# A change to a kernel

A Trainium2 kernel in raw Bass. Each change is traced through the code before it is run; then its result is given, and at the end why.

## The inputs

From the reference program:

~~~python
D_MODEL = 1024
BATCH = 1
SEQ = 1024
DEPTH = 1
PLE_DIM = 256
MIX_WIDTH = D_MODEL
POOL_WIDTH = MIX_WIDTH // 2
POOL_WINDOWS = (2, 4, 8, 16)
N_POOL_GROUPS = len(POOL_WINDOWS)
POOL_GROUP = POOL_WIDTH // N_POOL_GROUPS
HEAD_DIM = 64
ATTN_WIDTH = MIX_WIDTH - POOL_WIDTH
N_Q_HEADS = ATTN_WIDTH // HEAD_DIM
N_KV_HEADS = 2
GQA_GROUP = N_Q_HEADS // N_KV_HEADS
KV_WIDTH = N_KV_HEADS * HEAD_DIM
IN_WIDTH = POOL_WIDTH + ATTN_WIDTH + 2 * KV_WIDTH
WINDOW = 128
BLOCK = 128
D_FF = 4 * D_MODEL
LN_EPS = 1e-5
DEEPNORM_ALPHA = (2 * DEPTH) ** 0.25
DEEPNORM_BETA = (8 * DEPTH) ** -0.25
NEG_INF = -1e30
CHUNK = 64
N_PREV_CHUNKS = 8
BAND = (N_PREV_CHUNKS + 1) * CHUNK
H_A = 8
H_B = 8
W_A = H_A * HEAD_DIM
W_B = H_B * HEAD_DIM
W_MIX = W_A + W_B
W_IN = 3 * W_MIX
REL_CLIP = 128
SB_BLOCK = 128
D_FF_2 = 2816
CONV_WIDTH = 3
N_MOD = 6
EPS = 1e-6
_drawn_inputs = setup_inputs
def setup_inputs(seed=0):
    out = dict(first_inputs(seed))
    for name, value in second_inputs(seed + 1).items():
        if name != "x":
            out[name + "_2"] = value
    return out
def setup_inputs(seed=0):
    import zlib
    import numpy as np
    out = dict(_drawn_inputs(seed))
    spreads = {}
    factors = {'attn_sinks': 8.0, 'ln1_b': 2.676, 'b_ple_gate': 8.0, 'conv_b_2': 5.569}
    for name, (base, spread) in spreads.items():
        noise = np.random.default_rng([zlib.crc32(name.encode()), seed]).standard_normal(out[name].shape)
        drawn = base * np.exp(spread * noise) if base else spread * noise
        out[name] = __import__('jax').numpy.asarray(drawn.astype(out[name].dtype))
    for name, factor in factors.items():
        out[name] = (out[name] * factor).astype(out[name].dtype)
    return out
~~~

## The kernel

This version passes the check below. Parts that the changes do not touch are left out, as marked.

~~~python
import concourse.bass as bass
from concourse import mybir
from contextlib import ExitStack
F32 = mybir.dt.float32
F32R = mybir.dt.float32r
I32 = mybir.dt.int32
ALU = mybir.AluOpType
ACT = mybir.ActivationFunctionType
ds = bass.ds
P = 128
D = 1024
S = 1024
KT = D // P
RT = S // P
HB = 512
# ... lines 16 to 39 left out
def stream_table():
    table, unit, tile, chunk, loads = {}, 0, 0, 0, [0, 0]
    for name, n, units in SEGMENTS:
        rows, at = [], list(loads)
# ... lines 44 to 58 left out
SEG = stream_table()
class Chain:
    def __init__(self, eng, sem):
        self.eng, self.sem, self.base, self.n, self.at = eng, sem, 0, 0, None
    def enter(self, i, per):
        self.base += self.n
        self.at, self.per, self.n = i, per, 0
    def leave(self, times):
        assert self.n == self.per, (self.n, self.per)
        self.base, self.at, self.n = self.base + times * self.per, None, 0
# ... lines 69 to 75 left out
def build(nc, x, p, w_in, w_pool, pool_scale, attn_sinks, w_out, ln1_g, ln1_b, w_ff1, w_ff2,
# ... lines 77 to 83 left out
    with ctx:
        ctx.enter_context(nc.allow_non_contiguous_dma("per-feature vectors go to partitions"))
        def sem(name):
            return ctx.enter_context(nc.semaphore(name))
# ... lines 88 to 94 left out
        KB = 1024
# ... lines 96 to 99 left out
        R_S = region(20 * KB)
        R_W = region(10 * KB)
# ... lines 102 to 132 left out
        st_hi = place("st_hi", [P, 2, 10, P], F32R, R_S)
        st_lo = place("st_lo", [P, 2, 10, P], F32R, R_S + 10 * KB)
        raw = place("raw", [P, 2, 10 * P], F32, R_W)
# ... lines 136 to 192 left out
        ident_r = small("ident_r", [P, P], F32R)
        drop_r = small("drop_r", [P, P], F32R)
# ... lines 195 to 227 left out
        pd = ctx.enter_context(nc.psum_tensor("pd", [P, 2, 2 * HB], F32))
# ... lines 229 to 232 left out
        raw_in = [sem("raw_in0"), sem("raw_in1")]
        split_hi = sem("split_hi")
        w_ready = sem("w_ready")
# ... lines 236 to 324 left out
        b_s = sem("b_s")
        b_keep = sem("b_keep")
        b_stick = sem("b_stick")
# ... lines 328 to 346 left out
            return {"h1": 0, "h2": 8}[name]
        TILE = {n: SEG[n]["tile"] for n in SEG}
        CH = {n: SEG[n]["chunk"] for n in SEG}
        UN = {n: SEG[n]["unit"] for n in SEG}
        T_FF, T_UP = TILE["ffa"], TILE["upa"]
        NC2 = SEG["up"]["n"]
        order = [s_[0] for s_ in SEGMENTS]
        TPJ, n_ = {}, 0
# ... lines 355 to 361 stand in the diff
            hh, qt, c = BSTEPS[z % NB]
            nt = qt - 3 if c else min(qt + 1, 4)
            return z // NB, hh, qt, c, nt, 0 if c else qt + 1 - nt
        def half_of(z):
            pair, hh, qt = stick_step(z)[:3]
            return pair * 4 + qt // 4 * 2 + hh
        def half_ended(z):
            return half_of(z) if 0 <= z < NS and stick_step(z)[2:4] in ((3, 0), (7, 1)) else None
        JOBS1 = [("Q", 0), ("Q", 1)]
        JOBS2 = [("V", 0), ("V", 1), ("Q", 0), ("Q", 1), ("K", 0), ("K", 1), ("T", 0), ("T", 1)]
        NJ1, NJ2, NL2 = len(JOBS1), len(JOBS2), 6
        def job_plan(jobs, before, steps, total):
            work = [(e, kind, half, k) for e, (kind, half) in enumerate(jobs) if kind != "T" for k in range(KT)]
            parts = [[] for _ in range(total)]
            rest = work[before:]
            for g, w in enumerate(rest):
                parts[g * steps // len(rest)].append(w)
            for e, (kind, half) in enumerate(jobs):
                if kind == "T":
                    parts[total - 2 + half].append((e, kind, half, KT - 1))
# ... lines 382 to 389 left out
        PLAN_B = job_plan(JOBS2, 0, 21, NB)
        ALONE = [("V", 0), ("Q", 0), ("V", 1), ("Q", 1), ("K", 0), ("K", 1), ("T", 0), ("T", 1)]
# ... lines 392 to 394 left out
        def ended(part):
            return [(e, kind, half) for e, kind, half, k in part if k == KT - 1]
        def unit_of(name, i, c):
            seg = SEG[name]
            u, slot, load, t = seg["rows"][c]
            def val(per, base):
                return base if i is None else i * per + base
            if u == "M":
                j = sum(r_[0] == "M" for r_ in seg["rows"][:c])
                hi, lo = mv_hi[:, j % 4, :], mv_lo[:, j % 4, :]
                free = (m_rows, val(8, 8 * CH[name])) if j == 0 else None
                if name == "out2":
                    hi, lo = (w0_hi[:, j, :], w0_lo[:, j, :]) if j < 4 else (w1_hi[:, j - 4, :], w1_lo[:, j - 4, :])
                    free = (c0_done, 16) if j >= 4 else None
            else:
                T = TILE[name] + t
                nk = 10 if name == "gate" else 8
                hi = st_hi[:, T % 2, 0:nk, :].rearrange("p k n -> p (k n)")
                lo = st_lo[:, T % 2, 0:nk, :].rearrange("p k n -> p (k n)")
                free = (tile_done, val(seg["tiles"], T - 1))
                if (name, c) == ("in2a", 1):
                    hi, lo = (w_[:, :, :].rearrange("p k n -> p (k n)") for w_ in (wq_hi, wq_lo))
# ... lines 417 to 422 stand in the diff
        @block.sync
        def _(sp):
            w_in_t = w_in.rearrange("(k p) n -> p k n", p=P)
            ff1_t = w_ff1.rearrange("(k p) n -> p k n", p=P)
            gate_t = w_ple_gate.rearrange("(k p) n -> p k n", p=P)
            ple_t = w_ple.rearrange("(k p) n -> p k n", p=P)
            in2_t = w_in2.rearrange("(k p) n -> p k n", p=P)
            up_t = w_up.rearrange("(k p) n -> p k n", p=P)
            def raw_k(slot, a, b):
                return raw[:, slot, a * P:b * P].rearrange("p (k n) -> p k n", n=P)
            def room(name, i, c):
                g = UN[name] + c
                if i is None:
                    if g >= 2:
                        sp.wait_ge(w_ready, g - 1)
                else:
                    sp.wait_ge(w_ready, i * SEG[name]["units"] + (g - 1))
            for c, (u, slot, _, _) in enumerate(SEG["in"]["rows"]):
# ... lines 441 to 444 left out
                if c < 6:
                    col = c * P if c < 4 else 1024 + (c - 4) * P
                    sp.dma_start(raw_k(slot, 0, 8), w_in_t[:, :, col:col + P]).then_inc(raw_in[slot], 16)
                else:
                    for hh in range(2):
                        col = 512 + 64 * (c - 6) + 256 * hh
                        sp.dma_start(raw_k(slot, 0, 8)[:, :, 64 * hh:64 * hh + 64],
                                     w_in_t[:, :, col:col + 64]).then_inc(raw_in[slot], 16)
# ... lines 453 to 462 left out
            def out_unit(c):
                room("out", None, c)
                slot = SEG["out"]["rows"][c][1]
                if c < 4:
                    sp.dma_start(raw[:, slot, 0:D], w_out[c * P:(c + 1) * P, :]).then_inc(raw_in[slot], 16)
                else:
                    for hh in range(2):
                        at = HB + 64 * (c - 4) + 256 * hh
                        sp.dma_start(raw[64 * hh:64 * hh + 64, slot, 0:D], w_out[at:at + 64, :])\
                            .then_inc(raw_in[slot], 16)
# ... lines 473 to 482 left out
            def ff_units(name, i, i0):
                m, t = 0, 0 if name == "ffa" else 3
                for c, (u, slot, _, _) in enumerate(SEG[name]["rows"]):
                    room(name, None if isinstance(i, int) else i, c)
                    sp.sem_inc(loads, 1)
                    if u == "S":
                        sp.dma_start(raw_k(slot, 0, 8), ff1_t[:, :, ds((i * 4 + (4 * i0 + t)) * P, P)])\
                            .then_inc(raw_in[slot], 16)
                        t += 1
                    else:
                        sp.dma_start(raw[:, slot, 0:D], w_ff2[ds((i * 4 + (4 * i0 + m)) * P, P), :])\
                            .then_inc(raw_in[slot], 16)
# ... lines 495 to 499 left out
            with sp.Fori(0, SEG["gate"]["n"]) as i:
                for c, (u, slot, _, _) in enumerate(SEG["gate"]["rows"]):
                    room("gate", i, c)
                    sp.dma_start(raw_k(slot, 0, 8), gate_t[:, :, ds((i * 2 + c) * P, P)]).then_inc(raw_in[slot], 16)
                    sp.dma_start(raw_k(slot, 8, 10), ple_t[:, :, ds((i * 2 + c) * P, P)]).then_inc(raw_in[slot], 16)
            def in2_load(name, base, i, c):
                _, slot, _, _ = SEG[name]["rows"][c]
                room(name, i, c)
                at = (base + (c + 2) % 3 * 512) // P + c // 3
                sp.dma_start(raw_k(slot, 0, 8), in2_t[:, :, ds((i * 2 + at) * P, P)]).then_inc(raw_in[slot], 16)
# ... lines 510 to 519 left out
            for c, (u, slot, _, _) in enumerate(SEG["out2"]["rows"]):
                if c == 4:
                    sp.wait_ge(b_pv, 3 * NB)
                    sp.dma_start(rows3[:, :, :], x_mid.rearrange("(r p) n -> p r n", p=P)).then_inc(mid_in, 16)
                room("out2", None, c)
                sp.dma_start(raw[:, slot, 0:D], w_out2[c * P:(c + 1) * P, :]).then_inc(raw_in[slot], 16)
            def up_load(name, i, c, base, t, m):
                _, slot, _, _ = SEG[name]["rows"][c]
# ... lines 528 to 530 left out
                if m is None:
                    col = (at * 4 + (base + t // 2 + (t % 2) * (DFF2 // P))) * P
                    sp.dma_start(raw_k(slot, 0, 8), up_t[:, :, ds(col, P)]).then_inc(raw_in[slot], 16)
                else:
                    sp.dma_start(raw[:, slot, 0:D], w_down[ds((at * 4 + (base + m)) * P, P), :])\
                        .then_inc(raw_in[slot], 16)
# ... lines 537 to 555 left out
        def _(pool):
            def split(name, i, c):
                seg = SEG[name]
                u, slot, load, t = seg["rows"][c]
                g, size = UN[name] + c, 8 * P
                at = 0 if i is None else i
                def val(per, base):
                    return base if i is None else at * per + base
                pool.wait_ge(raw_in[slot], val(seg["per"][slot], load))
                if u == "M":
                    m = sum(r_[0] == "M" for r_ in seg["rows"][:c])
                    j, ch = m % 4, CH[name] + m // 4
                    if name == "out" and m == 0:
                        pool.wait_ge(s_done, 48)
                    if name == "out" and m >= 4:
                        if m == 4:
                            pool.wait_ge(pv_done, 64)
                        hi, lo = mw_hi[:, j, :], mw_lo[:, j, :]
                    else:
                        if j == 0 and ch > 0:
                            pool.wait_ge(m_rows, val(8, 8 * ch))
                        hi, lo = mv_hi[:, j, :], mv_lo[:, j, :]
                else:
                    T = TILE[name] + t
                    if name == "in2a" and (i, c) == (0, 2):
                        pool.wait_ge(tile_done, TILE["in2a"])
                        pool.wait_ge(ple_done, KT)
                    elif name in ("in2a", "in2b"):
                        w = T - TILE["in2a"] - 2
                        pool.wait_ge(jb_done, val(2 * NJ2, 4 * NJ1 + NJ2 * (w // 3) + 2 * (w % 3) + 2))
                    elif name == "in" and T >= 8:
                        pool.wait_ge(jb_done, NJ1 * (T - 7))
                    elif i is not None or T >= 2:
                        pool.wait_ge(tile_done, val(seg["tiles"], T - 1))
                    at_slot = (T + 1) % 2 if name in ("in2a", "in2b") else T % 2
                    hi = st_hi[:, at_slot, 0:size // P, :].rearrange("p k n -> p (k n)")
                    lo = st_lo[:, at_slot, 0:size // P, :].rearrange("p k n -> p (k n)")
                src = raw[:, slot, 0:size]
                nk = size // P
                pool.tensor_tensor(hi.rearrange("p (k n) -> p k n", n=P), src.rearrange("p (k n) -> p k n", n=P),
                                   ones[:, :].unsqueeze(1).to_broadcast([P, nk, P]), ALU.mult).then_inc(split_hi, 1)
                pool.wait_ge(split_hi, val(seg["units"], g + 1))
                pool.tensor_tensor(lo, src, hi.bitcast(F32), ALU.subtract).then_inc(w_ready, 1)
# ... lines 599 to 620 left out
            split("in", None, 0)
            split("in", None, 1)
# ... lines 623 to 630 left out
            pool.affine_select(out=bias1[:, :, :], in_=bias1[:, :, :], compare_op=ALU.is_gt, fill=-BIG,
                               base=0, pattern=[[0, 8], [1, 2 * P]], channel_multiplier=-1).then_inc(consts, 1)
            for name in ("in", "out"):
                for c in range(2 if name == "in" else 0, SEG[name]["units"]):
                    split(name, None, c)
            for c in range(2):
                split("ffa", None, c)
            pool.wait_ge(w_ready, UN["in2a"] + 2)
# ... lines 639 to 647 stand in the diff
            def passes(out_ap, a_hi, a_lo, b_hi, b_lo, start, stop, check=False):
                pe.matmul(out_ap, a_hi, b_hi, start=start, stop=False, skip_group_check=check)
                pe.matmul(out_ap, a_hi, b_lo, start=False, stop=False, skip_group_check=check)
                return pe.matmul(out_ap, a_lo, b_hi, start=False, stop=stop, skip_group_check=check)
            def transposes(name, src, kts, halves=(0, 1)):
                for half in halves:
                    for n, kt in enumerate(kts):
                        job = TPJ[name] + half * len(kts) + n
                        if job >= 4:
                            pe.wait_ge(tp_lo, job - 3)
                        for r in range(4):
                            last = pe.transpose(pt[:, job % 4, r * P:(r + 1) * P],
                                                src[:, half * 4 + r, kt * P:(kt + 1) * P], ident[:, :])
                        last.then_inc(tp_done, 1)
            def turn_job(name, half, n):
                job, src = TPJ[name] + 8 * half + n, rows3 if name == "m2" else acc
                kt = block_of(name, n)
                pe.wait_ge(tp_lo, job - 3)
                for r in range(4):
                    last = pe.transpose(pt[:, job % 4, r * P:(r + 1) * P],
                                        src[:, half * 4 + r, kt * P:(kt + 1) * P], ident[:, :])
# ... lines 669 to 690 left out
            def first_tiles(name, unit, ch):
                pe.wait_ge(w_ready, unit + 2)
# ... lines 693 to 714 left out
            def tile(i, per_u, u, per_t, t, rows=None, halves=None):
                pe.wait_ge(w_ready, i * per_u + (u + 1))
                if not isinstance(i, int) or t + per_t * i >= 2:
                    pe.wait_ge(t_free, i * per_t + (t - 1))
                if rows is not None:
                    pe.wait_ge(m_free, i * 8 + rows)
# ... lines 721 to 738 left out
            pe.wait_ge(w_ready, 1)
# ... lines 740 to 773 left out
            def jobs1(j, part):
                for e, _, half, k in part:
                    if k == 0:
                        if half == 0:
                            pe.wait_ge(w_ready, 7 + j)
# ... lines 779 to 783 left out
            def jobs2(i, q, part):
                for e, kind, half, k in part:
                    if k == 0 or kind == "T":
                        if kind != "T" and half == 0:
                            pe.wait_ge(w_ready, i * 6 + (UN["in2a"] + 3 * q + e // 2 + 1))
# ... lines 789 to 802 left out
            def soft_pair(W, prob, pT_hi, pT_lo, kv, st, i, per, pair, qk_ready, v_ready, before, beside):
                (q_hi, q_lo), (k_hi, k_lo), v = kv["q"], kv["k"], kv["v"]
                def scores(s):
                    hh, qt = s // 8, s % 8
                    n = min(qt, W - 1) + 1
                    k0 = (qt - n + 1) * P
# ... lines 809 to 827 left out
                def outputs(s):
                    hh, qt = s // 8, s % 8
                    n = min(qt, W - 1) + 1
                    if s == 0:
                        v_ready()
                        if st or pair:
                            pe.wait_ge(o_done, i * 2 + pair)
                    if s == 8:
                        pe.wait_ge(o_head, i * 2 + (pair + 1))
# ... lines 837 to 869 left out
            def scores1(g):
                j, hh, qt, n = step1(g)
# ... lines 872 to 876 left out
                b, k0 = slice(64 * hh, 64 * hh + 64), (qt + 1 - n) * P
                passes(pd[:, 1, g % 2 * HB:g % 2 * HB + n * P], q_hi[b, qt * P:(qt + 1) * P],
                       q_lo[b, qt * P:(qt + 1) * P], k_hi[b, k0:k0 + n * P],
                       k_lo[b, k0:k0 + n * P], True, True, True).then_inc(s_done, 1)
# ... lines 881 to 895 left out
            def outputs1(g):
                j, hh, qt, _ = step1(g)
# ... lines 898 to 902 left out
                if qt in (1, 4) and f:
                    pe.wait_ge(o_evac, 2 * f - (qt == 1))
# ... lines 905 to 930 left out
            def out_chunks(ch, u, hi, lo, name, tiles, second=None):
                for c in range(2):
                    pe.wait_ge(w_ready, u + 4 * c + 4)
# ... lines 934 to 972 left out
            def ff_chunk(i, last=False):
                for j in (2, 3):
                    chunk_tile("ff", i, j, 4, 4, T_FF, 8 * CH["ff"] if j < 3 else None)
                if not last:
                    chunk_tile("ff", i, 4, 4, 4, T_FF)
                    pe.wait_ge(x_used, i * 4 + (T_FF + 4))
                    pe.wait_ge(w_ready, i * 8 + (UN["ff"] + 4))
# ... lines 980 to 985 left out
                else:
                    def waits(r):
                        pe.wait_ge(t_free, i * 4 + (T_FF + 4 - r))
                        pe.wait_ge(m_free, i * 8 + (8 * CH["ff"] + r - 1))
                        if r:
                            pe.wait_ge(x_used, i * 4 + (T_FF + 3))
                            pe.wait_ge(w_ready, UN["ffb"] + 4)
# ... lines 993 to 1005 left out
            def gate_tile(c):
                slot = c % 2
                pe.wait_ge(w_ready, UN["gate"] + c + 1)
                pe.wait_ge(t_free, TILE["gate"] + c - 1)
# ... lines 1010 to 1017 left out
            def ple_tile(c):
                if c >= 2:
                    pe.wait_ge(ple_free, c)
                pe.wait_ge(w_ready, UN["gate"] + c + 1)
# ... lines 1022 to 1065 left out
            pe.wait_ge(t_free, TILE["gate"] + 7)
# ... lines 1067 to 1072 left out
            pe.wait_ge(w_ready, UN["in2a"] + 2)
            for half in range(2):
                if half:
                    pe.wait_ge(t_free, TILE["in2a"])
# ... lines 1077 to 1082 left out
            pe.wait_ge(w_ready, UN["in2a"] + 3)
# ... lines 1084 to 1087 left out
            for half in range(2):
                pe.wait_ge(jb_lo, 4 * NJ1 + 3 + half)
                for r in range(4):
                    last = pe.transpose(pd[:, 0, half * HB + r * P:half * HB + (r + 1) * P],
# ... lines 1092 to 1102 left out
                    last.then_inc(bias_mm, 1)
            def split_up_to(i, pp, n):
                pe.wait_ge(jb_lo, i * (2 * NL2) + (4 * NJ1 + NL2 * pp + n))
            with pe.Fori(0, 2) as i:
                for pp in range(2):
                    def before():
                        jobs2(i, pp + 1, PLAN_A[0])
                        bias_flip(i, pp)
# ... lines 1111 to 1131 stand in the diff
                if z >= 2:
                    pe.wait_ge(b_ws, z - 1)
                for j in range(nt):
                    last = pe.transpose(pt[:, 2 + z % 2, j * P:(j + 1) * P], stick[:, z % 3, j * P:(j + 1) * P],
                                        ident[:, :])
                last.then_inc(b_t, 1)
            def outputs3(z):
                pair, hh, qt, c, nt, kt0 = stick_step(z)
                v = att2[pair % 2]["v"]
                if z % NB == 0:
                    pe.wait_ge(jb_lo, 4 * NJ1 + NL2 * (5 + pair))
                    if pair == 0:
                        pe.wait_ge(o_done, 8)
                if qt % 4 == c == 0 and half_of(z) >= 2:
                    pe.wait_ge(o_rows, half_of(z) - 1)
                pe.wait_ge(b_ws, z + 1)
                o = pt[:, hh, (qt % 4) * P:(qt % 4 + 1) * P]
                for j in range(nt):
                    pe.matmul(o.rearrange("p (a b) -> p a b", b=64), wt_hi[:, z % 2, j * P:(j + 1) * P],
                              v[:, kt0 + j, :, hh, :], start=j == c == 0, stop=False, skip_group_check=True)
                    last = pe.matmul(o[:, 0:64], wt_lo[:, z % 2, j * P:(j + 1) * P], v[:, kt0 + j, 0, hh, :],
                                     start=False, stop=j == nt - 1 and (c == 1 or qt < 4), skip_group_check=True)
# ... lines 1154 to 1158 left out
            def turn_mixed(b, bank):
                if b < 8:
                    half, src = b // 4, rows2[:, :, b % 4 * P:(b % 4 + 1) * P]
                else:
                    half, src = b // 4 - 2, rows2[:, :, HB + b % 4 * P:HB + (b % 4 + 1) * P]
# ... lines 1164 to 1166 left out
            def first_half_row(n):
                r, h = n // 2, n % 2
                if n == 0:
                    pe.wait_ge(w_ready, UN["out2"] + 4)
# ... lines 1171 to 1173 left out
                for j in range(4):
                    last = passes(pd[:, 0, h * HB:(h + 1) * HB], actT_hi[:, j, r * P:(r + 1) * P],
# ... lines 1176 to 1178 left out
            def beside3(s):
                if s == 72:
                    pe.wait_ge(jb_lo, 4 * NJ1 + NL2 * 8)
                    pe.wait_ge(diag_rdy, 1)
                    spread_gate(0, pd[:, 0, :])
                elif 73 <= s < 77:
                    for b in range(2 * (s - 73), 2 * (s - 72)):
# ... lines 1186 to 1189 left out
                        turn_mixed(b, pd[:, 0, b % 2 * HB:(b % 2 + 1) * HB])
                elif 77 <= s < 93:
                    first_half_row(s - 77)
                elif 93 <= s < 97:
                    b = s - 85
                    if b == 8:
                        pe.wait_ge(o_rows, 14)
                        pe.wait_ge(c0_free, 16)
                    elif b >= 10:
                        pe.wait_ge(tp_lo, TPJ["o2"] + b - 1)
# ... lines 1200 to 1213 stand in the diff
                row(r, 0, CH["out2"] + 1, actT_hi, actT_lo, 4, 4, (w1_hi, w1_lo))
            pe.sem_inc(m_rows, 8)
            pe.sem_inc(tile_done, 24)
            pe.wait_ge(m_free, 8 * CH["out2"] + 8)
            pe.wait_ge(w_ready, UN["out2"] + 8)
            pe.wait_ge(tp_lo, TPJ["o2"] + 12)
            second_row(0)
            second_row(1)
            pe.wait_ge(o_rows, 16)
            for b in range(12, 16):
# ... lines 1224 to 1234 left out
            def up_chunk(i, name, nh, first, last=False):
                at = 0 if i is None else i
                per = 0 if i is None else 8
# ... lines 1238 to 1240 left out
                if not last:
                    pe.wait_ge(x_used, at * per + ready)
                    pe.wait_ge(w_ready, at * SEG[name]["units"] + (UN[name] + nh))
# ... lines 1244 to 1247 left out
                else:
                    def waits(r):
                        pe.wait_ge(t_free, ready - r)
                        pe.wait_ge(m_free, 8 * CH[name] + r - 1)
                        if r:
                            pe.wait_ge(x_used, ready - 2)
                            pe.wait_ge(w_ready, UN[name] + nh)
# ... lines 1255 to 1263 left out
        def _(act):
# ... lines 1265 to 1272 left out
            def tp_plain(name, n, hi_of):
                for b in n:
                    job = TPJ[name] + b
                    act.wait_ge(tp_done, job + 1)
                    act.activation(hi_of(b), pt[:, job % 4, :], ACT.Copy).then_inc(tp_hi, 1)
# ... lines 1278 to 1287 left out
            def to_actT(nk, k0=0):
                def f(b):
                    half, kt = b // nk, b % nk
                    return actT_hi[:, k0 + kt, half * HB:(half + 1) * HB]
                return f
            def tile_out(i, per, t, buf, func=ACT.Copy, **kw):
                act.wait_ge(tile_done, i * per + (t + 1))
                if not isinstance(i, int) or t + per * i >= 2:
                    act.wait_ge(x_used, i * per + (t - 1))
                act.activation(buf[:, t % 2, :], pd[:, t % 2, :], func, **kw).then_inc(t_free, 1)
            tp_plain("x", range(16), to_actT(8))
            act.wait_ge(vecs, 16 * 4)
            act.activation(c_act[:, :], c_col[:, :], ACT.Sigmoid).then_inc(c_ready, 1)
            for t in range(5):
                tile_out(0, 0, t, evac_att)
                if t:
                    act.wait_ge(pool_mm, t)
# ... lines 1305 to 1310 stand in the diff
                    src = pd[:, q_slot if kind == "Q" else 0, half * HB:(half + 1) * HB]
                    cols = slice(half * HB, (half + 1) * HB)
                    if kind == "V":
                        act.activation(v_cols[:, cols], src, ACT.Copy).then_inc(jb_hi, 1)
                    elif kind == "T":
                        act.activation(kv["v"][:, 4 * half:4 * half + 4, 0, :, :],
                                       src.rearrange("p (r h c) -> p r h c", h=2, c=64), ACT.Copy).then_inc(jb_hi, 1)
                    elif kind == "Q":
                        act.activation(kv["q"][0][:, cols], src, ACT.Copy, scale=QSCALE).then_inc(jb_hi, 1)
                    else:
                        act.activation(kv["k"][0][:, cols], src, ACT.Copy).then_inc(jb_hi, 1)
            def soft_pair(prob, pT_hi, W, st, sinks, i, per, jobs):
# ... lines 1323 to 1327 left out
                def parts(s):
# ... lines 1329 to 1332 left out
                    act.activation(pT_hi[:, s % 2, 0:n], ptT[:, s_at(W, s):s_at(W, s) + n], ACT.Copy).then_inc(pt_hi_s, 1)
                def sink_exps(hh):
                    if sinks is not None:
# ... lines 1336 to 1348 left out
            def value_hi(j):
                act.wait_ge(o_evac, 4 * j + 4)
                act.activation(actT_hi[:, 4 + j, :], o1T[:, j, :], ACT.Copy).then_inc(oc_hi, 1)
            def beside1(j, s):
                if j < 3:
                    job_hi(0, NJ1 * (j + 1), att1[(j + 1) % 2], ended(PLAN1[1][s]), None)
                elif s < 8 and s % 2 == 0:
                    if s == 0:
                        act.wait_ge(jb_done, 4 * NJ1)
                    act.activation(actT_hi[:, s // 2, :], ypool[:, s // 2, :], ACT.Copy).then_inc(yp_hi, 1)
# ... lines 1359 to 1367 left out
            def parts1(g):
                qt, n = step1(g)[2:]
                f = g // 8
                act.wait_ge(pt_done, g + 1)
                if f:
                    act.wait_ge(ov_done, 7 * (f - 1) + min(qt + 1, 7))
# ... lines 1374 to 1376 left out
            def evac1(f, half):
# ... lines 1378 to 1380 left out
                act.activation(o1T[b, j, half * HB:(half + 1) * HB], pt[b, half, :], ACT.Copy).then_inc(o_evac, 1)
# ... lines 1382 to 1395 left out
            act.dma_start(row_a[:, :], spread(ln1_g, 0, D)).then_inc(gb_in, 16)
            act.dma_start(row_b[:, :], spread(ln1_b, 0, D)).then_inc(gb_in, 16)
# ... lines 1398 to 1421 left out
            def weight_hi(name, i, c):
                hi, _, src, free, landed, _ = unit_of(name, i, c)
                act.wait_ge(*landed)
                if free:
                    act.wait_ge(*free)
                act.activation(hi, src, ACT.Copy).then_inc(split_hi, 1)
# ... lines 1428 to 1460 left out
            def gate_sig(c):
                act.wait_ge(tile_done, TILE["gate"] + c + 1)
# ... lines 1463 to 1476 left out
            def back_copy(c):
                act.wait_ge(back_mm, c + 1)
                act.activation(acc[:, :, c * P:(c + 1) * P], pt[:, 2:4, :].rearrange("p a (b n) -> p (a b) n", n=P),
                               ACT.Copy).then_inc(back_cp, 1)
# ... lines 1481 to 1504 left out
            def last_sig(half):
# ... lines 1506 to 1509 left out
                else:
                    act.wait_ge(tile_done, TILE["in2a"])
                act.activation(gate_s[:, 1, c], pd[:, 1, c], ACT.Sigmoid, bias=b_gate[:, 7:8]).then_inc(sig_half, 1)
# ... lines 1513 to 1518 left out
            def last_root(half):
                act.wait_ge(sq_rows, half + 1)
                act.activation(rms[:, 4 * half:4 * half + 4], pd[:, 0, half * HB:half * HB + 4], ACT.Sqrt,
                               bias=eps[:, 1:2], scale=1.0 / D).then_inc(rms_rows, 1)
# ... lines 1523 to 1546 left out
            with act.Fori(0, 2) as i:
                for pp in range(2):
# ... lines 1549 to 1554 left out
                    for hh in range(2):
                        act.wait_ge(bias_mm, i * 4 + (2 * pp + hh + 1))
                        act.activation(bias2[:, hh, :], pt[:, 2:4, :].rearrange("p a b -> p (a b)")[:, 0:NA],
                                       ACT.Copy).then_inc(bias_cp, 1)
                    soft_pair(prob2, pT2_hi, WA, 64 + 16 * pp, None, i, 32, lambda s: jobs(PLAN_A[1][s]))
            def signs(z):
                n = stick_step(z)[4] * P
                x = pd[:, 1, z % 2 * HB:z % 2 * HB + n]
                act.wait_ge(b_s, z + 1)
# ... lines 1564 to 1568 left out
                act.activation(stick[:, z % 3, 0:n], x, ACT.Sigmoid).then_inc(b_stick, 1)
            def turned_hi(z):
# ... lines 1571 to 1574 left out
                act.activation(wt_hi[:, z % 2, 0:n], pt[:, 2 + z % 2, 0:n], ACT.Copy).then_inc(b_wh, 1)
# ... lines 1576 to 1579 left out
            def mixed_hi(b, bank):
                job, half, kt = TPJ["o2"] + b, b // 4 % 2, b // 8 * 4 + b % 4
                act.wait_ge(tp_done, job + 1)
                act.activation(actT_hi[:, kt, half * HB:(half + 1) * HB], bank, ACT.Copy).then_inc(tp_hi, 1)
            def mix_weight_hi(c):
                hi, _, src, free, landed, _ = unit_of("out2", None, c)
                act.wait_ge(*landed)
                if free:
                    act.wait_ge(*free)
                act.activation(hi, src, ACT.Copy, scale=gab[:, c:c + 1]).then_inc(split_hi, 1)
            def beside3(s):
# ... lines 1591 to 1595 left out
                if s == 73:
                    act.wait_ge(bc_mm, 1)
                    act.wait_ge(oa_sq, 8)
                    act.activation(mix_gate[:, :], pd[:, 0, :], ACT.Copy).then_inc(gb_rows, 1)
                if 70 <= s < 74:
                    mix_weight_hi(s - 70)
                if 74 <= s < 78:
                    for b in range(2 * (s - 74), 2 * (s - 73)):
                        mixed_hi(b, pd[:, 0, b % 2 * HB:(b % 2 + 1) * HB])
                if 93 <= s < 97:
                    mix_weight_hi(s - 89)
                if 94 <= s < 98:
                    mixed_hi(s - 86, pd[:, 0, s % 2 * HB:(s % 2 + 1) * HB])
            act.wait_ge(o_done, 8)
            for s in range(NS + 6):
                if s < NS:
                    signs(s)
                if 3 <= s < NS + 3:
                    turned_hi(s - 3)
# ... lines 1615 to 1620 stand in the diff
                    out_rows, o = rows3_of(g)
                    act.wait_ge(b_pv, s - 4)
                    act.activation(out_rows, o[:, :, 0:64], ACT.Copy).then_inc(o_cp, 1)
            act.sem_inc(t_free, 24)
            def ob_square(r):
                act.activation(evac[:, 0, 0:HB], rows2[:, r, HB:D], ACT.Square, accum_out=ssq[:, 8 + r:9 + r])\
                    .then_inc(ob_sq, 1)
            def ob_root(half):
                c = slice(8 + 4 * half, 12 + 4 * half)
                act.wait_ge(ob_sq, 4 * half + 4)
                act.activation(rms[:, c], ssq[:, c], ACT.Sqrt, bias=eps[:, 1:2], scale=1.0 / HB).then_inc(ob_rms, 1)
            def m2_square(r):
# ... lines 1633 to 1635 left out
                act.activation(rms[:, r:r + 1], ssq[:, r:r + 1], ACT.Sqrt, bias=eps[:, 1:2], scale=1.0 / D)\
                    .then_inc(m2_rms, 1)
            def m2_scale(r):
                act.wait_ge(m2_rinv, r + 1)
                act.activation(rows3[:, r, :], acc[:, r, :], ACT.Copy, scale=rsq_m[:, r:r + 1]).then_inc(m2_row, 1)
# ... lines 1641 to 1659 left out
            act.activation(row_b[:, :], pt[:, 0:2, :].rearrange("p a b -> p (a b)"), ACT.Copy).then_inc(gb_rows, 1)
# ... lines 1661 to 1694 left out
            act.dma_start(row_g[:, :], spread(final_g_2, 0, D)).then_inc(g_in, 16)
# ... lines 1696 to 1703 left out
        def _(dve):
            ch = Chain(dve, vchain)
            link = ch.link
            def split(hi, lo, src, sem_):
                link(dve.tensor_copy(hi, src))
                dve.tensor_tensor(lo, src, hi.bitcast(F32), ALU.subtract).then_inc(sem_, 1)
# ... lines 1710 to 1720 left out
            def T(t_, nk, k0=0):
                return lambda b: t_[:, k0 + b % nk, (b // nk) * HB:(b // nk + 1) * HB]
            tp_lo_plain("x", range(16), T(actT_hi, 8), T(actT_lo, 8))
            dve.wait_ge(vecs, 16 * 4)
            split(pwr_hi[:, :, :], pwr_lo[:, :, :], pw[:, :, :], pw_split)
            dve.wait_ge(c_ready, 1)
            dve.tensor_tensor(c_act[:, :], c_act[:, :], c_col[:, :], ALU.mult).then_inc(ada_used, 2)
            for g in range(4):
# ... lines 1729 to 1732 left out
                src, w = u, 1
                for step in range(g + 1):
                    dst = sums[:, step % 2, :]
                    link(dve.tensor_copy(dst[:, 0:w], src[:, 0:w]))
                    link(dve.tensor_tensor(dst[:, w:S], src[:, w:S], src[:, 0:S - w], ALU.add))
                    src, w = dst, 2 * w
                link(dve.tensor_tensor(src[:, 0:w], src[:, 0:w], wcount[:, 0:w], ALU.mult))
                link(dve.tensor_tensor(src[:, 0:w], src[:, 0:w], u[:, 0:w], ALU.subtract))
                link(dve.scalar_tensor_tensor(out=src[:, w:S], in0=src[:, w:S], scalar=1.0 / w, in1=u[:, w:S],
                                              op0=ALU.mult, op1=ALU.subtract))
                dve.sem_inc(x_used, 1)
                if g:
                    dve.wait_ge(pool_mm, g)
                split(d_hi[:, :], d_lo[:, :], src, d_ready)
            dve.wait_ge(t_free, 5)
            split(att1[0]["k"][0][:, :], att1[0]["k"][1][:, :], evac_att[:, 0, :], x_used)
# ... lines 1749 to 1754 stand in the diff
                        continue
                    dve.wait_ge(jb_hi, i * (2 * NJ2) + (n + e + 1))
                    src = pd[:, q_slot if kind == "Q" else 0, half * HB:(half + 1) * HB]
                    cols = slice(half * HB, (half + 1) * HB)
                    if kind == "Q":
                        hi, lo = kv["q"]
                        dve.scalar_tensor_tensor(out=lo[:, cols], in0=src, scalar=QSCALE, in1=hi[:, cols].bitcast(F32),
                                                 op0=ALU.mult, op1=ALU.subtract).then_inc(jb_lo, 1)
                    elif kind == "K":
                        hi, lo = kv["k"]
                        dve.tensor_tensor(lo[:, cols], src, hi[:, cols].bitcast(F32), ALU.subtract).then_inc(jb_lo, 1)
                    else:
                        v = kv["v"][:, 4 * half:4 * half + 4, :, :, :]
                        dve.tensor_tensor(v[:, :, 1, :, :], src.rearrange("p (r h c) -> p r h c", h=2, c=64),
                                          v[:, :, 0, :, :].bitcast(F32), ALU.subtract).then_inc(jb_lo, 1)
            def soft_pair(prob, pT_hi, pT_lo, W, bias_ap, st, sinks, o_out, i, per, jobs):
                def top(s):
# ... lines 1772 to 1776 left out
                    link(dve.tensor_tensor_reduce(out=prob[:, s % 2, 0:n], in0=pd[:, 1, s_at(W, s):s_at(W, s) + n],
# ... lines 1778 to 1787 left out
                def low(s):
                    n = (min(s % 8, W - 1) + 1) * P
                    dve.wait_ge(pt_hi_s, i * per + (st + s + 1))
                    dve.tensor_tensor(pT_lo[:, s % 2, 0:n], ptT[:, s_at(W, s):s_at(W, s) + n], pT_hi[:, s % 2, 0:n].bitcast(F32),
                                      ALU.subtract).then_inc(pt_lo_s, 1)
# ... lines 1793 to 1818 left out
            def value_lo(j):
                dve.wait_ge(oc_hi, j + 1)
                dve.tensor_tensor(actT_lo[:, 4 + j, :], o1T[:, j, :], actT_hi[:, 4 + j, :].bitcast(F32),
                                  ALU.subtract).then_inc(oc_lo, 1)
            def beside1(j, s):
                if j < 3:
                    job_lo(0, NJ1 * (j + 1), att1[(j + 1) % 2], ended(PLAN1[1][s]), None)
                elif s < 8 and s % 2 == 0:
                    g = s // 2
                    dve.wait_ge(yp_hi, g + 1)
                    dve.tensor_tensor(actT_lo[:, g, :], ypool[:, g, :], actT_hi[:, g, :].bitcast(F32),
                                      ALU.subtract).then_inc(yp_lo, 1)
                elif s in (8, 10, 12):
                    value_lo((s - 8) // 2)
            def top1(g):
                j, hh, qt, n = step1(g)
# ... lines 1835 to 1852 left out
            def low1(g):
                qt, n = step1(g)[2:]
                dve.wait_ge(pt_hi_s, g + 1)
                c0 = (2 * qt + 1 - n) * P
                dve.tensor_tensor(pT1_lo[:, c0:c0 + n * P], pt[:, 2 + g % 2, 0:n * P],
                                  pT1_hi[:, c0:c0 + n * P].bitcast(F32), ALU.subtract).then_inc(pt_lo_s, 1)
# ... lines 1859 to 1884 left out
            def turned_lo(name, bs):
                for b in bs:
                    job, kt = TPJ[name] + b, b % 8
                    c = slice(b // 8 * HB, (b // 8 + 1) * HB)
                    if b % 2:
                        odd[0] += 1
                        dve.wait_ge(tp_odd, odd[0])
                        dve.tensor_tensor(actT_lo[:, kt, c], turned_f[:, b % 4, :], actT_hi[:, kt, c].bitcast(F32),
                                          ALU.subtract).then_inc(tp_lo, 1)
# ... lines 1894 to 1931 left out
            def weight_lo(name, i, c):
                hi, lo, src, _, _, n = unit_of(name, i, c)
                dve.wait_ge(split_hi, n)
                dve.tensor_tensor(lo, src, hi.bitcast(F32), ALU.subtract).then_inc(w_ready, 1)
# ... lines 1936 to 1992 left out
            def gate_sum(c):
                dve.wait_ge(t_free, TILE["gate"] + c + 1)
# ... lines 1995 to 2074 left out
            def tails(z):
                pair, hh, qt, c, nt, kt0 = stick_step(z)
# ... lines 2077 to 2082 left out
                dve.wait_ge(b_stick, z + 1)
                dve.tensor_tensor(w, w, tail[:, f % 2, c1 - n + 1:c1 + 1], ALU.mult).then_inc(b_w, 1)
            def turned_lo3(z):
                n = stick_step(z)[4] * P
                dve.wait_ge(b_wh, z + 1)
                dve.tensor_tensor(wt_lo[:, z % 2, 0:n], pt[:, 2 + z % 2, 0:n], wt_hi[:, z % 2, 0:n].bitcast(F32),
                                  ALU.subtract).then_inc(b_ws, 1)
# ... lines 2090 to 2105 left out
            def mix_weight_lo(c):
                hi, lo, src, _, _, n = unit_of("out2", None, c)
                dve.wait_ge(split_hi, n)
                dve.scalar_tensor_tensor(out=lo, in0=src, scalar=gab[:, c:c + 1], in1=hi.bitcast(F32),
                                         op0=ALU.mult, op1=ALU.subtract).then_inc(w_ready, 1)
# ... lines 2111 to 2120 left out
            def beside3(s):
# ... lines 2122 to 2131 left out
                if 74 <= s < 78:
                    for b in range(2 * (s - 74), 2 * (s - 73)):
                        mixed_lo(b, pd[:, 0, b % 2 * HB:(b % 2 + 1) * HB])
# ... lines 2135 to 2139 left out
                    mix_weight_lo(s - 89)
                if 94 <= s < 98:
                    mixed_lo(s - 86, pd[:, 0, s % 2 * HB:(s % 2 + 1) * HB])
            link(dve.memset(tail[:, :, S:S + 1], 1.0))
            for s in range(NS + 7):
                if 1 <= s <= NS:
                    tails(s - 1)
                if 3 <= s < NS + 3:
                    turned_lo3(s - 3)
# ... lines 2149 to 2154 stand in the diff
                    out_rows, o = rows3_of(g)
                    dve.wait_ge(o_cp, g + 1)
                    dve.tensor_tensor(out_rows, out_rows, o[:, :, 64:P], ALU.add).then_inc(o_rows, 1)
            dve.sem_inc(x_used, 24)
            dve.sem_inc(m_free, 8)
            def gated_row(r, row_gate, gt, mf, sem_wait):
                sem_wait()
                dve.wait_ge(m_free, mf)
                link(dve.tensor_tensor(gt[:, :], pdr(r), row_gate[:, :], ALU.mult))
                dve.tensor_tensor(acc[:, r, :], acc[:, r, :], gt[:, :], ALU.add).then_inc(m_free, 1)
            def second_sum(r):
                done = 8 * (CH["out2"] + 1) + r
                dve.wait_ge(m_rows, done + 1)
                dve.wait_ge(m_free, done)
# ... lines 2169 to 2177 left out
            def m2_low(bs):
                for b in bs:
                    job, kt = TPJ["m2"] + b, block_of("m2", b)
                    c = slice(b // 8 * HB, (b // 8 + 1) * HB)
                    if b % 2:
                        odd[0] += 1
                        dve.wait_ge(tp_odd, odd[0])
                        dve.tensor_tensor(actT_lo[:, kt, c], turned_f[:, b % 4, :], actT_hi[:, kt, c].bitcast(F32),
                                          ALU.subtract).then_inc(tp_lo, 1)
# ... lines 2187 to 2290 left out
~~~

## The check

Each version is built for the chip and then run in the instruction-level simulator with its race detector on. The run must end, and the outputs must be finite and agree with the reference within bounds. A version can fail by a data race, a semaphore race, a deadlock, NaN or inf, wrong values, a read of memory that it has not written, or a refusal by the build. The simulator fills memory that was never written with NaN and refuses most reads of bytes that still belong to an earlier tile.

## Change 1, to the kernel above

~~~diff
--- before.py
+++ after.py
@@ -355,7 +355,7 @@
         for name, k in (("x", 16), ("h1", 16), ("h2", 16), ("p", 4), ("o2", 16), ("m2", 16)):
             TPJ[name] = n_
             n_ += k
-        BSTEPS = [(hh, qt, c) for qt in range(8) for hh in range(2) for c in range(1 + (qt > 3))]
+        BSTEPS = [(hh, qt, c) for qt in range(8) for c in range(1 + (qt > 3)) for hh in range(2)]
         NB = len(BSTEPS)
         NS = 4 * NB
         def stick_step(z):
@@ -417,6 +417,14 @@
                     free = None
             return (hi, lo, raw[:, slot, 0:10 * P if name == "gate" else D], free, (raw_in[slot], val(seg["per"][slot], load)),
                     val(seg["units"], UN[name] + c + 1))
+        def stick_unit(u):
+            slot, at = (UN["in2a"] + u) % 2, (TILE["in2a"] + u + 1) % 2
+            hi, lo = (w_[:, at, 0:8, :].rearrange("p k n -> p (k n)") for w_ in (st_hi, st_lo))
+            landed = SEG["in2a"]["rows"][u % 6][2] + u // 6 * 48
+            return hi, lo, raw[:, slot, 0:D], (raw_in[slot], landed), UN["in2a"] + u + 1
+        def next_unit(q, e):
+            u = {1: 3 * q + 2, 3: 3 * q + 3, 5: 3 * q + 4}[e]
+            return u if 17 <= u < 24 else None
         def block_of(name, n):
             return (n + 4) % 8 if name == "m2" else n % 8
         block = ctx.enter_context(nc.Block())
@@ -639,9 +647,8 @@
             for i in range(SEG["in2a"]["n"]):
                 for c in range(2 if i == 0 else 0, SEG["in2a"]["units"]):
                     split("in2a", i, c)
-            with pool.Fori(0, SEG["in2b"]["n"]) as i:
-                for c in range(SEG["in2b"]["units"]):
-                    split("in2b", i, c)
+            for c in range(5):
+                split("in2b", 0, c)
         @block.tensor
         def _(pe):
             pe.wait_ge(base_consts, 1)
@@ -1111,21 +1118,26 @@
                     soft_pair(WA, prob2, pT2_hi, pT2_lo, att2[pp], 64 + 16 * pp, i, 32, 4 + pp,
                               lambda: split_up_to(i, pp, 4), lambda: split_up_to(i, pp, 6),
                               before, lambda s: jobs2(i, pp + 1, PLAN_A[1][s]))
-            def scores3(z):
-                pair, hh, qt, c, nt, kt0 = stick_step(z)
+            def scores3(z0):
+                pair, _, qt, c, nt, kt0 = stick_step(z0)
                 (q_hi, q_lo), (k_hi, k_lo) = att2[pair % 2]["q"], att2[pair % 2]["k"]
-                if z >= 2:
-                    pe.wait_ge(b_stick, z - 1)
-                if z % NB == 0:
+                if z0:
+                    pe.wait_ge(b_stick, z0)
+                if z0 % NB == 0:
                     pe.wait_ge(jb_lo, 4 * NJ1 + NL2 * (4 + pair) + 4)
-                b, k0 = slice(64 * hh, 64 * hh + 64), kt0 * P
-                o = pd[:, 1, z % 2 * HB:z % 2 * HB + nt * P]
-                last = passes(o, q_hi[b, qt * P:(qt + 1) * P], q_lo[b, qt * P:(qt + 1) * P],
-                              k_hi[b, k0:k0 + nt * P], k_lo[b, k0:k0 + nt * P], True, c == 1, True)
+                k0 = kt0 * P
+                o = [pd[:, 1, hh * HB:hh * HB + nt * P] for hh in range(2)]
+                for n, (q, k) in enumerate(((q_hi, k_hi), (q_hi, k_lo), (q_lo, k_hi))):
+                    for hh in range(2):
+                        b = slice(64 * hh, 64 * hh + 64)
+                        last = pe.matmul(o[hh], q[b, qt * P:(qt + 1) * P], k[b, k0:k0 + nt * P], start=n == 0,
+                                         stop=n == 2 and c == 1, skip_group_check=True)
+                        if n == 2 and c == 1:
+                            last.then_inc(b_s, 1)
                 if c == 0:
-                    last = pe.matmul(o[:, (nt - 1) * P:nt * P], ident_r[:, :], drop_r[:, :], start=False, stop=True,
-                                     skip_group_check=True)
-                last.then_inc(b_s, 1)
+                    for hh in range(2):
+                        pe.matmul(o[hh][:, (nt - 1) * P:nt * P], ident_r[:, :], drop_r[:, :], start=False, stop=True,
+                                  skip_group_check=True).then_inc(b_s, 1)
             def turn3(z):
                 nt = stick_step(z)[4]
                 pe.wait_ge(b_w, z + 1)
@@ -1200,14 +1212,14 @@
                     turn_mixed(b, pd[:, 0, b % 2 * HB:(b % 2 + 1) * HB])
             scores3(0)
             for s in range(NS + 4):
-                if s + 1 < NS:
-                    scores3(s + 1)
                 if s >= 4:
                     outputs3(s - 4)
                 if s < 3 * NB:
                     jobs2(0, 5 + s // NB, PLAN_B[1][s % NB])
                 else:
                     beside3(s)
+                if s and s % 2 == 0 and s < NS:
+                    scores3(s)
                 if 2 <= s < NS + 2:
                     turn3(s - 2)
             def second_row(r):
@@ -1305,6 +1317,13 @@
                     act.activation(ypool[:, t - 1, :], pt[:, 0:2, :].rearrange("p a b -> p (a b)"), ACT.Copy,
                                    scale=pscale[:, t - 1:t]).then_inc(pool_out, 1)
             tile_out(0, 0, 5, evac_att)
+            def stick_weight_hi(ends, q):
+                for e, kind, half in ends:
+                    u = next_unit(q, e) if kind != "T" and half else None
+                    if u is not None:
+                        hi, _, src, landed, _ = stick_unit(u)
+                        act.wait_ge(*landed)
+                        act.activation(hi, src, ACT.Copy).then_inc(split_hi, 1)
             def job_hi(i, n, kv, ends, q, q_slot=0):
                 for e, kind, half in ends:
                     act.wait_ge(jb_done, i * (2 * NJ2) + (n + e + 1))
@@ -1615,6 +1634,7 @@
                 if 1 <= s <= 3 * NB:
                     job_hi(0, 4 * NJ1 + NJ2 * (5 + (s - 1) // NB), att2[((s - 1) // NB + 1) % 2],
                            ended(PLAN_B[1][(s - 1) % NB]), 5 + (s - 1) // NB)
+                    stick_weight_hi(ended(PLAN_B[1][(s - 1) % NB]), 5 + (s - 1) // NB)
                 beside3(s)
                 g = half_ended(s - 5)
                 if g is not None:
@@ -1749,6 +1769,13 @@
             dve.wait_ge(v_done, 1)
             split(att1[0]["v"][:, :, 0, :, :], att1[0]["v"][:, :, 1, :, :],
                   ptT.rearrange("p (r h c) -> p r h c", h=2, c=64), x_used)
+            def stick_weight_lo(ends, q):
+                for e, kind, half in ends:
+                    u = next_unit(q, e) if kind != "T" and half else None
+                    if u is not None:
+                        hi, lo, src, _, n = stick_unit(u)
+                        dve.wait_ge(split_hi, n)
+                        dve.tensor_tensor(lo, src, hi.bitcast(F32), ALU.subtract).then_inc(w_ready, 1)
             def job_lo(i, n, kv, ends, q, q_slot=0):
                 for e, kind, half in ends:
                     if kind == "V":
@@ -2149,6 +2176,7 @@
                 if 1 <= s <= 3 * NB:
                     job_lo(0, 4 * NJ1 + NJ2 * (5 + (s - 1) // NB), att2[((s - 1) // NB + 1) % 2],
                            ended(PLAN_B[1][(s - 1) % NB]), 5 + (s - 1) // NB)
+                    stick_weight_lo(ended(PLAN_B[1][(s - 1) % NB]), 5 + (s - 1) // NB)
                 beside3(s)
                 g = half_ended(s - 6)
                 if g is not None:
~~~

### Trace

1. The diff, in order.
 - `BSTEPS`: loop order becomes qt, c, hh.
 - `stick_unit`, `next_unit`: new views of `st_hi`, `st_lo`, `raw`, with counts on `raw_in`, `split_hi`, `w_ready`.
 - Pool: the `in2b` loop shrinks to `split("in2b", 0, c)` for c in 0..4.
 - `scores3(z0)`: computes both heads into `pd[:, 1, 0:HB]` and `pd[:, 1, HB:]`; waits on `b_stick`, increments `b_s` twice.
 - PE stick loop: `scores3(s)` on even s, now after `outputs3(s - 4)` and the jobs.
 - ACT: `stick_weight_hi` defined, called after `job_hi`.
 - DVE: `stick_weight_lo` defined, called after `job_lo`.

2. Step order. qt 0..3 give two steps each, qt 4..7 four each, so NB = 24 and NS = 96. Entries 0..7 are (0,0,0), (1,0,0) up to (1,3,0); entries 8..11 are (0,4,0), (1,4,0), (0,4,1), (1,4,1); entries 20..23 are qt 7. NB is even, so hh = z % 2. `half_ended` fires at z = 6, 7, 22, 23 of each pair with g = 0, 1, 2, 3, in order.

3. Does the new order break accumulation in `o = pt[:, hh, ...]`? `start=j == c == 0` clears the bits of a whole bank over the written quadrants, as the Trainium skill's PSUM page states. Bank hh sees qt4 c0, qt4 c1, qt5 c0, the same sequence as before, because the other head uses the other bank. No open group loses its bits. The `tail[:, f % 2, ...]` carry depends on how `f` is formed, in lines left out; nothing is concluded from it.

4. `scores3`. z0 = 0 has no `b_stick` wait; z0 = 2 waits 2, z0 = 12 waits 12, z0 = 94 waits 94. Both banks of `pd[:, 1]` are then consumed by ACT's sigmoids of z0-2 and z0-1. Each head starts its own bank with n == 0 and closes with n == 2 when c == 1, or with the drop matmul when c == 0. `b_s` rises once per head either way. The two heads' row tiles (partitions 0-63, 64-127) target different banks, so they do not meet in one bank. This part closes.

5. Weight units. `next_unit` gives 17, 18, 19 for q = 5, then 20, 21, 22 for q = 6, then 23 for q = 7; u = 24 and 25 return None. Pool covers 12..16 in its five `in2b` splits. Together units 0..23 are each split once. With 48 work items spread over 21 parts, e = 1 ends at item 15, part 15*21//48 = 6, so ACT takes unit 17 at s = 7. It has waited for `jb_done` of e = 1, so the tile of unit 15, which shares the slot, is free.

6. Is Pool's unit 16 ordered before ACT's unit 17? The load of 17 needs `w_ready` at UN+16, which is unit 15 only. The V jobs of q = 5 also need only UN+16. Pool's hi of 16 waits for a job end of q = 4. No printed line puts Pool's `split_hi` increment for 16, or its `w_ready` increment, before those of ACT and DVE for 17. DVE waits for `split_hi` at UN+18, covering both hi writes but not Pool's lo of 16. On paper, PE's wait for UN+17 could therefore be met by DVE's increment. In ordinary timing Pool has long finished unit 16. This is a possible semaphore race, dependent on schedule or on the strictness of the detector.

7. The moved call. Before, PE at s issued `scores3(s + 1)` ahead of `outputs3(s - 4)`. Now PE at even s issues `outputs3(s - 4)`, jobs, `scores3(s)`, `turn3(s - 2)`. First trips: at s = 0 no outputs and no second call, so `b_s` reaches 2 from z = 0, 1. At s = 2, `scores3(2)` waits `b_stick` 2, provided by ACT after `signs(0)` and `signs(1)`; `b_s` reaches 4. At s = 4, `outputs3(0)` waits `b_ws` 1. DVE gives that in `turned_lo3(0)` at its s = 3, needing ACT's `turned_hi(0)` at s = 3, after `signs(3)`, whose score came from `scores3(2)`. It passes. So ordinary outputs need only ACT trip s - 1, which the scores cover.

8. Does any wait in `outputs3` reach further ahead? `if qt % 4 == c == 0 and half_of(z) >= 2: pe.wait_ge(o_rows, half_of(z) - 1)`. At PE s = 12, z = 8 is (hh 0, qt 4, c 0) and `half_of(8)` = 0 + 2 + 0 = 2, so PE waits for `o_rows` >= 1. The final count of 16 equals 4 pairs times 4 halves, so the first increment is g = 0's. `half_ended(s - 6)` gives g = 0 for z = 6, at DVE s = 12.

9. What does DVE pass first at s = 12? The loop prints `tails(11)`, then `turned_lo3(9)`, and only afterwards the `o_rows` add. `turned_lo3(9)` waits for `b_wh` >= 10. That tenth increment is ACT's `turned_hi(9)`, at ACT s = 12, behind `signs(12)`. `signs(12)` does `act.wait_ge(b_s, z + 1)`, so 13.

10. Who gives `b_s` 13? z = 0..11 come from `scores3(0)` to `scores3(10)`, total 12. The thirteenth is in `scores3(12)`, issued by PE at s = 12 after `outputs3(8)`. PE is stopped there on `o_rows` >= 1. The ring is PE `o_rows` -> DVE `b_wh` 10 -> ACT `b_s` 13 -> PE. The Trainium skill's PSUM page has matmuls start and complete in program order, and ACT and DVE queues as strict FIFO, so none steps over its wait.

11. Does another route open it? The ACT copy for g = 0 at s = 11 waits `b_pv` 7, given by `outputs3(6)` at PE s = 10, so `o_cp` is not the obstacle. In the old order `scores3(12)` was issued at PE s = 11 and z = 8 was the same step, so the old ring was open. The new call sits one trip later and behind the wait.

12. Weighing. The possible ambiguity on `split_hi` and `w_ready` lies at s = 7 and depends on schedule or detector. The ring at s = 12 is met on every schedule, with all three waits printed. The forecast is a run that stops with PE, ACT and DVE waiting on each other; a semaphore race report for units 16 and 17 is the second candidate.

Verdict before the run: it deadlocks (chance of passing: 3 in 100).

### Result

The version failed with a semaphore race.

~~~text
SemaphoreRace: Activation (I-11551) increments semaphore 102:split_hi from 107 to 108 and is not ordered after Pool (I-946)'s wait for it >= 107, which can be met by Pool (I-944) (incremented it to 107) and also by this update: on hardware the wait may pass after either.
~~~

## Trying a fix

Step 6 found this: 107 is Pool's own wait in `split("in2b", 0, 4)`, unit 16; 108 is `stick_weight_hi` for unit 17. ACT must first see unit 16's `w_ready`, 107. Steps 8 to 10 still hold, so `scores3(s)` also moves ahead of `outputs3(s - 4)`.

~~~diff
--- before.py
+++ after.py
@@ -1213,4 +1213,6 @@
             scores3(0)
             for s in range(NS + 4):
+                if s and s % 2 == 0 and s < NS:
+                    scores3(s)
                 if s >= 4:
                     outputs3(s - 4)
@@ -1219,6 +1221,4 @@
                 else:
                     beside3(s)
-                if s and s % 2 == 0 and s < NS:
-                    scores3(s)
                 if 2 <= s < NS + 2:
                     turn3(s - 2)
@@ -1322,6 +1322,7 @@
                     u = next_unit(q, e) if kind != "T" and half else None
                     if u is not None:
-                        hi, _, src, landed, _ = stick_unit(u)
+                        hi, _, src, landed, n = stick_unit(u)
                         act.wait_ge(*landed)
+                        act.wait_ge(w_ready, n - 1)
                         act.activation(hi, src, ACT.Copy).then_inc(split_hi, 1)
             def job_hi(i, n, kv, ends, q, q_slot=0):
~~~

Pool's `w_ready` 107 follows its wait on `split_hi`, so ACT's 108 follows both, and so does DVE's `w_ready` 108. At s = 12 `b_s` reaches 14 before `outputs3(8)` waits, which opens the ring; `scores3(s)` waits for `b_stick` s, as the old call did in that trip. The remaining risk is left-out lines: how `tails` forms `f`, and buffer waits suited to the old `BSTEPS`. A pass is more likely than not. Chance of passing: 77 in 100.

The patched version passed the check.

The run confirms both edits together; none was tested alone, so the ring of steps 8 to 10 stays a recount, and the patched version was not run on a chip. The ACT wait is a cure at unit 17. For `split_hi` alone an ACT wait for `split_hi` 107 would be enough by the rule (not run); the wait on `w_ready` also puts DVE's 108 after Pool's 107. For units 18 to 23 the same wait adds order that `split_hi` does not need. Calling `scores3(s)` first takes back the change's order within the trip. The forecast's risk about `tails` was a guess at left-out lines.

## Why change 1 failed

The rule for a `>=` wait on increments of 1, as here, is that an increment which the wait did not count must be ordered after that wait, or after the increments the wait counted. Before the change Pool alone split units 2 to 23, counted from `UN["in2a"]`. ACT's next one came at s = 70, behind `jb_done` of q = 7, whose K job had waited for unit 23's `w_ready`. The change puts ACT's increment for unit 17 at s = 7, where nothing orders it after any part of Pool's unit 16.

The rule of the ring is that a wait must not stand in front of the instruction its own release needs.

The chip's outcome is unclear. If Pool's wait passes early, each core reads only partitions that it wrote itself, and the Trainium skill's GPSIMD page has a core start its next instruction when its share of the one before is finished. However, DVE's `w_ready` for unit 17 could also pass PE's wait for unit 16 before Pool's lo is written, though unit 16 would have to be very late (not run).

The trace in hindsight. Step 6 reached the missing order and named both engines' `split_hi` increments, but looked at PE's `w_ready` wait and not at Pool's own `pool.wait_ge(split_hi, ...)`, which the message names. It then leaned on "ordinary timing". Step 12 called the fault dependent on schedule or detector and ranked it below the ring. The missing order holds on every schedule, since the check reports absent ordering rather than an observed swap. Steps 5 and 6 had already placed it at s = 7, ahead of s = 12.

The ring in steps 8 to 11 recounts correctly. It was not met in a run, as the race stopped the check first. The patched version does not have it: `scores3(12)` is issued at the top of s = 12, before that wait.

To carry over. When a change hands the tail of a counted sequence from one engine to another on the same semaphore, check that the new engine's first increment is ordered after the old engine's last wait on it, or after the increments which that wait counted, whatever the usual timing, and rank that gap by where it first occurs.
